# Transformer block: attention beside state-space heads, gated feed-forward, final norm

A Trainium2 kernel in Tile, and a series of changes to it. Each change is traced through the code, then its result is given.

The kernel runs attention and a state-space branch, mixes both into `x1`, and applies a gated feed-forward layer most of whose products use seven-multiplication block schemes, in two halves of 1024 columns. Matrix operands are split into `hi` and `lo` parts, the copy usually on the scalar engine and the subtraction on the vector engine or gpsimd, and `mm3` sums three matmuls in PSUM. In `gate_up_phase`, `Proj` objects run `one`, `two` and `three`, with each `three` delayed into the next object's turn; in `down_phase`, sums go from the PSUM pools `dx` and `dy` into the `acc` tiles, and `End` normalises them and stores `out`. Tile makes the semaphores and the slot waits, while `Ordered` and `Pinned` keep chosen instructions in program order.

## The inputs

The reference program's inputs, by name, type and shape:

~~~text
x: float32 [1, 2048, 1024]
norm_mix_g: float32 [1, 1024]
w_in: float32 [1, 1024, 2048]
ssm_lam_re: float32 [1, 32, 64]
ssm_lam_im: float32 [1, 32, 64]
ssm_log_dt: float32 [1, 32]
ssm_b_re: float32 [1, 32, 64, 16]
ssm_b_im: float32 [1, 32, 64, 16]
ssm_c_re: float32 [1, 32, 16, 64]
ssm_c_im: float32 [1, 32, 16, 64]
ssm_d: float32 [1, 32, 16]
ssm_w_glu: float32 [1, 512, 512]
ssm_b_glu: float32 [1, 512]
attn_rel_bias: float32 [1, 8, 257]
norm_ssm_out_g: float32 [1, 512]
norm_att_out_g: float32 [1, 512]
w_out: float32 [1, 1024, 1024]
norm_ffn_g: float32 [1, 1024]
w_gate: float32 [1, 1024, 2816]
w_up: float32 [1, 1024, 2816]
w_down: float32 [1, 2816, 1024]
norm_final_g: float32 [1024]
~~~

## The kernel

This version passes the check below. Parts that the changes do not touch are left out, as marked.

~~~python
import math
from contextlib import ExitStack
from itertools import chain, cycle, islice
import concourse.bass as bass
import concourse.tile as tile
from concourse import mybir
from concourse.masks import make_identity
F32 = mybir.dt.float32
F32R = mybir.dt.float32r
I32 = mybir.dt.int32
AF = mybir.ActivationFunctionType
ALU = mybir.AluOpType
AX = mybir.AxisListType
P = 128
SEQ, D = 2048, 1024
KT = D // P
DS = 512
NG, CH, NS = 32, 16, 64
NPR = NG // 2
L = 8
NC = SEQ // L
GB, GP = 4, 2
H, HD = 8, 64
SB = 512
NSB = SEQ // SB
FF = 2816
NF = FF // P
HALF = 1024
EPS = 1e-6
LAG = 2
WB = 3
OPEN, GSTART = 119, 122
R1 = 13
SGB = 2
ON_POOL = 2, 5, 7
RA1, RA2 = 2, 12
QS = 4, 5, 6, 7, 0, 1, 2, 3
HTA = -12, -9
HTS = -8, -6
HTP = 2
LIGHT = 0.8
SL = 1
LPH = 2
V0 = 0, 4
DB, XB = 3, 2
SW = 15
CUT = -8, -2, 2, 7, 13, 19, 24
CUTL = -8, -2, 2, 7, 13, 19, 23
ORDER = "sptf"
PINA = True
YL = 8
YX = 9
X1B = 6
TAIL = (0, 512), (512, 256), (768, 256)
MAGIC = 12582912.0
F2 = NF // 2
SB_, CB_, GB_ = 5, 5, 10
DG = 3
DGROUPS = (3, 3, 3, 2), (3, 3, 3)
LATER = 230
TAILF = 9, 10, 20, 21
class Ordered:
    def __init__(self, tc):
        self.tc = tc
    def matmul(self, *a, **b):
        return self.tc.keep_in_program_order(self.tc.nc.tensor.matmul(*a, **b))
    def transpose(self, *a, **b):
        return self.tc.keep_in_program_order(self.tc.nc.tensor.transpose(*a, **b))
class Pinned:
    def __init__(self, tc, eng):
        self.tc, self.eng = tc, eng
    def __getattr__(self, name):
        f = getattr(self.eng, name)
        return lambda *a, **b: self.tc.keep_in_program_order(f(*a, **b))
class K:
    def __init__(self, tc, io):
        self.tc, self.nc, self.io = tc, tc.nc, io
        self.n = 0
        self.te = Ordered(tc)
        self.ta = self.te if PINA else tc.nc.tensor
        self.V, self.A, self.Q = (Pinned(tc, e) for e in (tc.nc.vector, tc.nc.scalar, tc.nc.sync))
    def pk(self):
        return self.tc.alloc_tile_pool(name="pk", bufs=1, side="right", reuse_waits="tile")
    def t(self, pool, tag, shape, dt=F32, **kw):
        self.n += 1
        return pool.tile(list(shape), dt, tag=tag, name=f"{tag}_{self.n}", **kw)
def f32(ap):
    return ap.bitcast(F32)
def newton(k, pool, ps, n, w, V=None):
    V = V or k.nc.vector
    v, f, y, o = (k.t(pool, t, [P, w], bufs=2) for t in ("nv", "nf", "ny", "no"))
    V.tensor_scalar(v[:], ps, 1.0 / n, EPS, op0=ALU.mult, op1=ALU.add)
    V.tensor_copy(f[:], v[:].bitcast(I32))
    V.tensor_scalar(f[:], f[:], -0.5, 1597463007.0, op0=ALU.mult, op1=ALU.add)
    V.tensor_copy(y[:].bitcast(I32), f[:])
    V.tensor_scalar(v[:], v[:], -0.5, None, op0=ALU.mult)
    for a, b in ((y, o), (o, y), (y, o)):
        V.tensor_tensor(f[:], a[:], a[:], op=ALU.mult)
        V.tensor_tensor(f[:], f[:], v[:], op=ALU.mult)
        V.scalar_tensor_tensor(b[:], f[:], 1.5, a[:], op0=ALU.add, op1=ALU.mult)
    return o
def tok_sums(k, te, ps, c, sq):
    for i in range(4):
        te.matmul(ps[:, c + i : c + i + 1], sq[:, i * P : (i + 1) * P], k.ones[:], start=True, stop=True)
def spread(k, te, pb, o, c):
    for i in range(4):
        te.transpose(pb[:, i * P : (i + 1) * P], o[:, c + i : c + i + 1].to_broadcast([P, P]), k.ident[:])
def rstd_steps(k, te, psum, pool, tag, sq, n, out, **kw):
    nt = out.shape[-1] // P
    ps = k.t(psum, *tag, **kw)
    sqs = sq if isinstance(sq, list) else [sq]
    for i in range(nt):
        for m, sq in enumerate(sqs):
            te.matmul(ps[:, i : i + 1], sq[:, i * P : (i + 1) * P], k.ones[:], start=m == 0, stop=m == len(sqs) - 1)
    with k.tc.high_priority():
        o = newton(k, pool, ps[:, :nt], n, nt)
    yield
    pb = k.t(psum, *tag, **kw)
    for i in range(nt):
        te.transpose(pb[:, i * P : (i + 1) * P], o[:, i : i + 1].to_broadcast([P, P]), k.ident[:])
    k.nc.scalar.copy(out, pb[:, : nt * P])
    yield
def mm3(te, out, whi, wlo, xhi, xlo, first, last, **kw):
    te.matmul(out, whi, xhi, start=first, stop=False, **kw)
    te.matmul(out, whi, xlo, start=False, stop=False, **kw)
    te.matmul(out, wlo, xhi, start=False, stop=last, **kw)
def split(k, hi, lo, raw, lo_eng=None, hi_eng=None):
    nc = k.nc
    (hi_eng or nc.scalar).copy(hi, raw)
    (lo_eng or nc.gpsimd).tensor_tensor(lo, raw, f32(hi), op=ALU.subtract)
def ssm_prologue(k, ident, S):
    tc, nc, io = k.tc, k.nc, k.io
    V = nc.vector
    with tc.tile_pool(name="pro", bufs=1) as p:
        lr, li, ld = (k.t(p, n, [P, NPR]) for n in ("lr", "li", "ld"))
        nc.gpsimd.dma_start(lr[:], io["lam_re"])
        nc.gpsimd.dma_start(li[:], io["lam_im"])
        nc.gpsimd.dma_start(ld[:], io["log_dt"])
        br, bi, cr, ci = (k.t(p, n, [P, NPR, CH]) for n in ("br", "bi", "cr", "ci"))
        nc.gpsimd.dma_start(br[:], io["b_re"])
        nc.gpsimd.dma_start(bi[:], io["b_im"])
        nc.gpsimd.dma_start(cr[:], io["c_re"])
        nc.gpsimd.dma_start(ci[:], io["c_im"])
        ddt = k.t(p, "ddt", [CH, NG])
        nc.gpsimd.dma_start(ddt[:], io["ssm_d"])
        yield
        V.tensor_scalar(ci[:], ci[:], -1.0, None, op0=ALU.mult)
        cnt = [0]
        def sm(dt=F32):
            cnt[0] += 1
            return k.t(p, f"s{cnt[0]}", [P, NPR], dt)
# ... lines 152 to 158 left out
        def tt(a, b, op):
            o = sm()
            V.tensor_tensor(o[:], a[:], b[:], op=op)
            return o
        def stt(a, s, b, op0, op1):
            o = sm()
            V.scalar_tensor_tensor(o[:], a[:], s, b[:], op0=op0, op1=op1)
            return o
        def rnd(a, s):
            m = ts(a, s, MAGIC, ALU.mult, ALU.add)
            return ts(m, MAGIC, None, ALU.subtract)
        def poly(r, cs):
            o = ts(r, cs[0], cs[1])
            for c in cs[2:]:
                o = tt(o, r, ALU.mult)
                o = ts(o, c, None, ALU.add)
            return o
        def pow2(kk):
            f = ts(kk, 127.0, 8388608.0, ALU.add, ALU.mult)
            i = sm(I32)
            V.tensor_copy(i[:], f[:])
            return i
# ... lines 181 to 233 left out
            def v(m):
                a = k.t(p, tag + m, [P, w])[:, :n]
                if len(shape) == 3:
                    return a.rearrange("p (a b c) -> p a b c", a=shape[0], b=shape[1])
                return a.rearrange("p (a b) -> p a b", a=shape[0])
# ... lines 239 to 254 left out
        def bc(a, n):
            return a.unsqueeze(2).to_broadcast([P, NPR, n])
# ... lines 257 to 261 left out
        V.tensor_copy(pi[:, :, 1:2], ai[:].unsqueeze(2))
        def extend(tr, ti, base, n, **kw):
            def b(a):
                return a[:, :, base : base + 1].to_broadcast([P, NPR, n])
# ... lines 266 to 271 left out
        def pc(a, qs, n):
            return a[:, qs, :n].unsqueeze(3).to_broadcast([P, 4, n, CH])
        def rc(a, qs):
            return a[:, qs, L - 1 :: -1].unsqueeze(3).to_broadcast([P, 4, L, CH])
        def cc(a, qs, n):
            return a[:, qs].unsqueeze(2).to_broadcast([P, 4, n, CH])
# ... lines 278 to 280 left out
        yield
        def products(out, n, xr, xi, yr, yi, neg):
            ops = (ALU.add, ALU.subtract) if neg else (ALU.subtract, ALU.add)
            t1, t2 = (k.t(p, m, [P, 576])[:, : 64 * n].rearrange("p (a b c) -> p a b c", a=4, b=n) for m in ("cm1", "cm2"))
            for o, op, y1, y2 in ((out[0], ops[0], yr, yi), (out[1], ops[1], yi, yr)):
                k.V.tensor_tensor(t1, xr, y1, op=ALU.mult)
                yield
                k.V.tensor_tensor(t2, xi, y2, op=ALU.mult)
                yield
                k.V.tensor_tensor(o, t1, t2, op=op)
                yield
        def pair(n):
            ts = [k.t(p, f"vw{i}", [P, 576], bufs=4)[:, : 64 * n] for i in range(2)]
            return ts, [t.rearrange("p (a b c) -> p a b c", a=4, b=n) for t in ts]
# ... lines 295 to 350 left out
RING = "hi0x", "lo0x", "hi1x", "lo1x", "hi2x", "lo2x", "xt", "xt"
def u_phase(k, ident, S, aw, front):
    tc, nc, io = k.tc, k.nc, k.io
    with ExitStack() as cx:
        po = cx.enter_context(tc.tile_pool(name="uo", side="right", bufs=1, reuse_waits="tile"))
        p1 = cx.enter_context(tc.tile_pool(name="u1", side="right", bufs=1, reuse_waits="tile"))
        psum = cx.enter_context(tc.tile_pool(name="ups", bufs=6, space=bass.MemoryType.PSUM, reuse_waits="tile"))
        psum2 = cx.enter_context(tc.tile_pool(name="ups2", bufs=2, space=bass.MemoryType.PSUM, reuse_waits="tile"))
# ... lines 359 to 363 left out
        def ring(q):
            return k.t(aw, RING[q], [P, SB], bufs=2 if q > 5 else 1)
        def pair(b, q):
            pool, x = (po, "o") if b % 2 else (aw, "")
            return tuple(k.t(pool, f"{n}{q}{x}", [P, 512], F32R) for n in ("hi", "lo"))
        def load(b):
            xts = [ring(q) for q in range(KT)]
            for q, xt in enumerate(xts):
                Q.dma_start(xt[:], io["xp"][q * P : (q + 1) * P, 2 * b : 2 * b + 2, :].rearrange("p j c -> p (j c)"))
            return xts
# ... lines 374 to 406 left out
        def mm(b, f, ps, q):
            fs = slice(f * P, (f + 1) * P)
            mm3(te, ps[:], wh[:, q, fs], wl[:, q, fs], X[b][q][0][:], X[b][q][1][:], q == 0, q == KT - 1)
        def sums(b):
            ST[b] = newton(k, p1, ST[b][:], D, 4, V)
        def spread_(b):
# ... lines 413 to 417 left out
        def evac(b, f, ps):
            us = k.t(p1, "us", [P, 2, NC], bufs=4)
            V.tensor_tensor(us[:], ps[:].rearrange("p (j c) -> p j c", j=2), pbs[b][:].rearrange("p (j c) -> p j c", j=2), op=ALU.mult)
            nc.gpsimd.dma_start(S["u"][f * P : (f + 1) * P, 2 * b : 2 * b + 2, :], us[:])
        def group(b, f, roots=None):
            ps = k.t(psum, "ps", [P, 512])
            for q in range(KT):
                if q == 4 and roots is not None:
                    spread_(roots)
                mm(b, f, ps, q)
            return ps
        def evacs(b, pss):
            for f in range(4):
                evac(b, f, pss[f])
        pss = [k.t(psum, "ps", [P, 512]) for _ in range(4)]
        pro = ssm_prologue(k, ident, S)
        def do(n):
            for _ in range(n):
                next(pro)
# ... lines 437 to 468 left out
def ssm_unit(k, p, psum, S, b, eng):
    nc = k.nc
    F = GB * CH
    U = k.t(p, "U", [P, GB, NC])
    def load(out, in_):
        ins = nc.sync.dma_start(out, in_)
        if b == 0:
            k.tc.keep_in_program_order(ins)
# ... lines 477 to 488 left out
    X = k.t(p, "X", [P, 2, GP, NC])
# ... lines 490 to 501 left out
    def step(dst, src, e, n):
# ... lines 503 to 509 left out
        eng.tensor_tensor(dst, dst, t2[:, :, :, :n], op=ALU.add)
    def carry(dst, end, i0, n):
        for c in range(2):
            for e in range(2):
# ... lines 514 to 532 left out
    XG = k.XG
# ... lines 534 to 539 left out
    Y = k.t(p, "X", [P, GB, NC])
# ... lines 541 to 551 left out
SSM_N = YL + GP + 7 + 7 + 3 + 4  + YX + GP
class Unit:
    def __init__(self, gen, n, s0, s1, pre=0, done=0, light=1):
        self.gen, self.n, self.s0, self.s1, self.pre, self.done = gen, n, s0, s1, pre, done
        self.room = lambda a, b: sum(light if s % 4 == LPH else 1 for s in range(a, b))
    def advance(self, s):
        if s < self.s0 - self.pre:
            return
        want = 1
# ... lines 561 to 564 left out
        while self.done < want:
            self.done += 1
            if next(self.gen, self) is self:
                self.done = 1 << 30
def att_phase(k, ident, S):
    tc, nc, io = k.tc, k.nc, k.io
    with ExitStack() as cx:
        aw = tc.alloc_tile_pool(name="aw", reuse_waits="tile", bufs=1, side="right")
        hT, vts, qk, keep = {}, {}, {}, {}
        def load_w(sb, n):
            w = k.t(aw, "w", [P, 2, 1024], F32R, bufs=WB)
            if sb == 0:
                raw = k.t(aw, "raw", [P, 1024], bufs=2)
                pin = n in (0, 4)
                (k.Q if pin else nc.sync).dma_start(raw[:], io["w_qk"][n] if n < 8 else io["w_v"][n - 8])
                split(k, w[:, 0], w[:, 1], raw[:], k.V if pin else k.wlo_eng, k.A if pin else None)
                keep[n] = w
            else:
                nc.sync.dma_start(f32(w[:]), S["ws"][n])
            return w[:, 0], w[:, 1]
        def keep_w(n):
            if n in keep:
                (k.Q if n in (0, 4) else nc.sync).dma_start(S["ws"][n], f32(keep.pop(n)[:]))
        def hT_unit(sb, q0=0, q1=KT):
            hi, lo = hT.setdefault(sb, ([], []))
            ts = slice(sb * SB, (sb + 1) * SB)
            xts = {}
            V, A, Q = (k.V, k.A, k.Q) if sb == 0 else (nc.vector, nc.scalar, nc.sync)
            def load(q):
                if q < q1:
                    x = RING[q] if sb == 0 and q < 2 * DB else None
                    xts[q] = k.t(aw, x, [P, SB]) if x else k.t(aw, "xt", [P, SB], bufs=XB)
                    Q.dma_start(xts[q][:], io["xt"][q * P : (q + 1) * P, ts])
            ahead = 2 if sb else KT
            for q in range(q0, q0 + ahead):
                load(q)
            def low(q):
                V.tensor_tensor(lo[q][:], xts[q][:], f32(hi[q][:]), op=ALU.subtract)
            for q in range(q0, q1):
                yield
                load(q + ahead)
                xt = xts[q]
                for v, n in zip(hT[sb], ("hi", "lo")):
                    v.append(k.t(aw, f"{n}{q}x" if q < DB and sb % 2 else f"{n}{q}", [P, SB], F32R))
                V.scalar_tensor_tensor(xt[:], xt[:], k.gm[:, q : q + 1], S["rsn"][:, ts], op0=ALU.mult, op1=ALU.mult)
                A.copy(hi[q][:], xt[:])
                if sb == 0 and q:
                    low(q - 1)
                if sb or q == KT - 1:
                    low(q)
            yield
        def qk_unit(sb, pr):
            ws = [load_w(sb, n) for n in (pr, 4 + pr)]
            yield
            hi, lo = hT[sb]
            if (sb, pr) == (0, 0):
                ts = [[k.t(aw, f"{n}{q}x", [P, SB], F32R) for n, q in (("hi", hh), ("lo", hh), (("hi", "lo")[hh], 2))] for hh in range(2)]
            else:
                ts = [(k.t(aa, "q2h", [P, SB], F32R, bufs=3), k.t(aa, "q2l", [P, SB], F32R, bufs=3), k.t(aa, "k2", [P, 2 * SB], F32R, bufs=3)) for _ in range(2)]
            qk[sb, pr] = ts
            if sb > 0:
                for hh in range(2):
                    nc.sync.dma_start(f32(ts[hh][2][:, :SB]), S["k"][(sb - 1) % 2, 2 * pr + hh])
            both = (sb, pr) == (0, 0)
            pss = []
            for c in range(2):
                if c == 0 or not both:
                    cc = range(2) if both else (c,)
                    pss += [k.t(pfs, "pf", [P, 512]) for _ in cc]
                    for q in range(KT):
                        cs = slice(q * P, (q + 1) * P)
                        for m in cc:
                            wh, wl = ws[m]
                            mm3(k.ta, pss[m][:], wh[:, cs], wl[:, cs], hi[q][:], lo[q][:], q == 0, q == KT - 1)
                            if q == 2:
                                keep_w(4 * m + pr)
                        if q < KT - 1:
                            yield
                ps = pss[c]
                for hh in range(2):
                    q2h, q2l, k2 = ts[hh]
                    a = slice(hh * 64, hh * 64 + 64)
                    o = slice(64 - hh * 64, 128 - hh * 64)
                    if c == 0:
                        nc.scalar.activation(q2h[a, :], ps[a, :], AF.Copy, scale=-0.125)
                        nc.vector.scalar_tensor_tensor(q2l[a, :], ps[a, :], -0.125, f32(q2h[a, :]), op0=ALU.mult, op1=ALU.subtract)
                        nc.sync.dma_start(f32(q2h[o, :]), f32(q2h[a, :]))
                        nc.sync.dma_start(f32(q2l[o, :]), f32(q2l[a, :]))
                    else:
                        nc.scalar.copy(k2[a, -SB:], ps[a, :])
                        nc.vector.tensor_tensor(k2[o, -SB:], ps[a, :], f32(k2[a, -SB:]), op=ALU.subtract)
                        if sb < NSB - 1:
                            nc.sync.dma_start(S["k"][sb % 2, 2 * pr + hh], f32(k2[:, -SB:]))
                yield
        QK_N = 1 + 2 * KT
# ... lines 660 to 684 left out
        V_N = 1 + 4 * 4
# ... lines 686 to 688 left out
        def load_nb(h):
            nb = k.t(aa, "nb", [P, 640], bufs=2)
            nc.sync.dma_start(nb[:], S["nbm"][h])
            return nb
# ... lines 693 to 777 left out
        def operands():
            for _ in hT_unit(0):
                pass
            table()
        pro = u_phase(k, ident, S, aw, (lambda: next(first), operands))
        pfs = cx.enter_context(tc.tile_pool(name="apf", bufs=2, space=bass.MemoryType.PSUM, reuse_waits="tile"))
        pps = k.pro_psum = tc.alloc_tile_pool(name="apro", bufs=6, space=bass.MemoryType.PSUM, reuse_waits="tile")
# ... lines 785 to 791 left out
        pv = cx.enter_context(tc.tile_pool(name="av", reuse_waits="tile", bufs=8))
        aa = cx.enter_context(tc.tile_pool(name="aa", reuse_waits="tile", bufs=1))
        sp = tc.alloc_tile_pool(name="ssm", reuse_waits="tile", bufs=1)
        psum = cx.enter_context(tc.tile_pool(name="aps", bufs=1, space=bass.MemoryType.PSUM, reuse_waits="tile"))
        psum2 = cx.enter_context(tc.tile_pool(name="aps2", bufs=1, space=bass.MemoryType.PSUM, reuse_waits="tile"))
        units = []
        for sb in range(NSB):
            g0 = sb * 32
            C = CUT if sb < NSB - 1 else CUTL
# ... lines 801 to 810 left out
        N = len(steps)
# ... lines 812 to 831 left out
PY, PZ = 8, 1
MIX_N = 17 + PY + PZ
def mix_phase(k, S, bank):
    tc, nc, io = k.tc, k.nc, k.io
    te = k.te
    with ExitStack() as cx:
        rx = ExitStack()
        my = rx.enter_context(tc.tile_pool(name="my", reuse_waits="tile", bufs=1, side="right"))
        mz = rx.enter_context(tc.tile_pool(name="mz", reuse_waits="tile", bufs=1, side="right"))
# ... lines 841 to 844 left out
        BIG = ("big", [P, 1024])
        W, Wg = {}, {}
        def load_wg():
            for q in range(4):
# ... lines 849 to 851 left out
                split(k, wgh[:], wgl[:], raw[:], nc.vector)
        def load_wo(n, pool, tag, **kw):
            raw = k.t(pool, tag, [P, 1024], **kw)
            nc.sync.dma_start(raw[:], io["w_out"][QS[n] * P : (QS[n] + 1) * P, :])
            return raw
        def split_wo(raws):
            for n, q in enumerate(QS):
                W[q] = k.t(mx, f"woh{q}", [P, D], F32R), k.t(mx, f"wol{q}", [P, D], F32R)
                raw = raws[n] if n < len(raws) else load_wo(n, wr, "xt")
                split(k, W[q][0][:], W[q][1][:], raw[:], nc.vector if n % 2 else nc.gpsimd)
# ... lines 862 to 873 left out
        yrs = [None]
        def load(sb, one=False):
            b = B()
            b.o = {}
            yt = k.t(my, "ys", [P, 4, SB], bufs=2)
            b.ys, b.g = [yt[:, f] for f in range(4)], []
            if sb % 2 == 0:
                yrs[0] = k.t(my, "yr", [P, 4, L, 128])
                for f in range(4):
                    nc.sync.dma_start(yrs[0][:, f], S["y"][f * P : (f + 1) * P, :, sb * 64 : sb * 64 + 128])
            yv = b.yr = yrs[0][:, :, :, (sb % 2) * 64 : (sb % 2 + 1) * 64]
            fs = [slice(0, 4)] if one else [slice(f, f + 1) for f in range(4)]
            for s in fs:
                nc.scalar.activation(yt[:, s].rearrange("p f (c j) -> p f c j", j=L), yv[:, s].rearrange("p f j c -> p f c j"), AF.Gelu_apprx_tanh)
            for f in range(4):
                gh, gl = k.t(my, f"gh{f}", [P, SB], F32R), k.t(my, f"gl{f}", [P, SB], F32R)
                split(k, gh[:], gl[:], b.ys[f], nc.vector)
                b.g.append((gh, gl))
            return b
        def load_a(b, sb):
            b.ya = [k.t(mw, f"ya{f}", [P, SB])[:] for f in range(4)]
            for f in range(4):
                nc.sync.dma_start(b.ya[f], S["ya"][sb, f * P : (f + 1) * P])
            b.sqa = squares(b.ya)
        def glu(b, bank, late=False):
            def by8(a):
                return a.rearrange("p (a b) -> p a b", a=L)
# ... lines 901 to 919 left out
        def rstd1(b, c, ps):
            tok_sums(k, te, ps, 0, b.sqs if c else b.sqa)
            with tc.high_priority():
                b.o[c] = newton(k, mz, ps[:, :4], DS, 4)
        def rstd2(b, c, pb):
            for f, (y, g) in enumerate(zip((b.ya, b.ys)[c], (ga, gs)[c : c + 1] * 4)):
                nc.vector.scalar_tensor_tensor(y, y, g[:, f : f + 1], pb, op0=ALU.mult, op1=ALU.mult)
        def big():
            return k.t(psum, *BIG)
# ... lines 929 to 936 left out
        def mixed(b, c):
            for n, (q, y) in enumerate(zip(QS[4 * c : 4 * c + 4], (b.ya, b.ys)[c])):
                mt = k.t(mx, f"m{q}", [P, 2, SB], F32R)
                mh, ml = b.m[q] = mt[:, 0], mt[:, 1]
                split(k, mh, ml, y, nc.gpsimd if n % 2 else nc.vector)
# ... lines 942 to 982 left out
        mw = rx.enter_context(tc.tile_pool(name="mw", reuse_waits="tile", bufs=2, side="right"))
        wr = rx.enter_context(tc.tile_pool(name="wr", reuse_waits="tile", bufs=2, side="right"))
# ... lines 985 to 1000 left out
        def bk():
            nonlocal psum
            psum = k.psum
            return bank() if psum is None else big()
# ... lines 1005 to 1015 left out
        for sb in range(NSB):
# ... lines 1017 to 1030 left out
            for n in range(4):
# ... lines 1032 to 1044 left out
                if (sb, n) == (NSB - 1, 1):
                    rx.close()
                    k.ga1 = tc.alloc_tile_pool(name="ga1", reuse_waits="tile", bufs=1, side="right")
                    k.gr = tc.alloc_tile_pool(name="gr", reuse_waits="tile", bufs=2, side="right")
                    wr = cx.enter_context(tc.tile_pool(name="wr2", reuse_waits="tile", bufs=2, side="right"))
# ... lines 1050 to 1057 left out
EARLY, LATE = (B11, T1, T2, B21, T3), (B22, T4)
PRE0 = {(2, 1): 1, (2, 2): 1, (2, 3): 1, (3, 0): 2, (3, 1): 1}
def in_turn(n, load, first, second):
    for q in range(n + 1):
        if q:
# ... lines 1063 to 1068 left out
def weight_steps(k, S, tile, tile1):
    nc = k.nc
    V = nc.vector
    st = {}
    def put(f, n, a):
        nc.sync.dma_start(S["wc"][f, n], a[:])
    def load(f):
        st[f] = []
        for r, c in ((0, 0), (0, 1), (F2, 0), (F2, 1)):
            a = tile()
            nc.sync.dma_start(a[:], k.io["w_down"][(f + r) * P : (f + r + 1) * P, c * 512 : (c + 1) * 512])
            st[f].append(a)
# ... lines 1081 to 1090 left out
    def second(f):
        a11, _, a12, _, s1 = st.pop(f)
        V.tensor_tensor(a11[:], s1[:], a11[:], op=ALU.subtract)
        put(f, T2, a11)
        V.tensor_tensor(a12[:], a12[:], a11[:], op=ALU.subtract)
        put(f, B22, a12)
# ... lines 1097 to 1099 left out
def pre_steps(k, S, hf, tile, deep, tile1=None):
    nc = k.nc
    V = nc.vector
    t0 = hf * HALF
    st = {}
    def put(q, n, b):
        nc.sync.dma_start(S["hc"][hf, n, :, q], b)
    def load(q):
        st[q] = []
        for r, c in ((0, 0), (0, 1), (4, 0), (4, 1)):
            b = tile()[:]
            ts = slice(t0 + c * 512, t0 + c * 512 + 512)
            nc.sync.dma_start(b, S["x1"][(q + r) * P : (q + r + 1) * P, ts])
            st[q].append((b, q + r, ts))
    def first(q):
# ... lines 1115 to 1117 left out
        for n, b in ((B11, b11), (B21, b21), (B22, b22)):
            put(q, n, b)
        t = (tile1 or tile)()[:]
        V.tensor_tensor(t, b12, b11, op=ALU.subtract)
        put(q, T1, t)
        V.tensor_tensor(b12, b22, b12, op=ALU.subtract)
        put(q, T3, b12)
        st[q].append(t)
    def second(q):
        b11, b12, b21, b22, t = st.pop(q)
        V.tensor_tensor(b22, b22, t, op=ALU.subtract)
        put(q, T2, b22)
        V.tensor_tensor(b21, b21, b22, op=ALU.subtract)
        put(q, T4, b21)
    if deep:
        for q in range(6):
            for d, f in ((2, second), (1, first), (0, load)):
                if 0 <= q - d < 4:
                    f(q - d)
            yield
    else:
        yield from in_turn(4, load, first, second)
def build(k, S, hf, pool, ns):
    hT = {}
    for n in ns:
        hi, lo = hT[n] = tuple(k.t(pool, f"{m}{n}", [P, 4, 512], F32R) for m in ("hi", "lo"))
        with k.tc.high_priority():
            for q in range(4) if hf == 0 else (slice(0, 4),):
                k.nc.sync.dma_start(f32(lo[:, q]), S["hc"][hf, n, :, q])
        for q in range(4):
            split(k, hi[:, q], lo[:, q], f32(lo[:, q]), k.nc.gpsimd if q % 2 else k.nc.vector)
    return hT
def gate_up_phase(k, S):
    tc, nc, io = k.tc, k.nc, k.io
    V, te = nc.vector, k.te
    with ExitStack() as cx:
        ga = cx.enter_context(tc.tile_pool(name="ga", reuse_waits="tile", bufs=1, side="right"))
        gp = cx.enter_context(tc.tile_pool(name="gp", reuse_waits="tile", bufs=4))
        g2 = cx.enter_context(tc.tile_pool(name="g2", reuse_waits="tile", bufs=2))
        gb = cx.enter_context(tc.tile_pool(name="gb", reuse_waits="tile", bufs=1))
        psum = {n: cx.enter_context(tc.tile_pool(name=f"gps{n}", bufs=b, space=bass.MemoryType.PSUM, reuse_waits="tile")) for n, b in (("W", 2), ("X", 3), ("Y", 3))}
        def bank(n):
            return k.t(psum[n], n, [P, 512])
        xr = rstd_steps(k, te, psum["X"], k.mf, ("X", [P, 512]), k.last, D, S["rsn"][:, (NSB - 1) * SB :])
        raws = cycle((k.gr,) * 2 + (g2,) * 2)
        class Proj:
            def __init__(self, hT, w, f, post):
                self.hT, self.post = hT, post
                r0, r1 = (k.t(next(raws), "raw", [P, 1024]) for _ in range(2))
                nc.sync.dma_start(r0[:], w[f])
                nc.sync.dma_start(r1[:], w[f + F2])
                self.a11, self.a12, a21, self.a22 = r0[:, :512], r0[:, 512:], r1[:, :512], r1[:, 512:]
                def s(x, y, op):
                    o = k.t(gb, "S", [P, 512], bufs=SB_)
                    V.tensor_tensor(o[:], x, y, op=op)
                    return o[:]
                self.s1 = s(a21, self.a22, ALU.add)
                self.s2 = s(self.s1, self.a11, ALU.subtract)
                self.s3 = s(self.a11, a21, ALU.subtract)
                self.s4 = s(self.a12, self.s2, ALU.subtract)
            def product(self, n, raw, ps, first):
                c = k.t(gb, "c", [P, 2, 512], F32R, bufs=CB_)
                split(k, c[:, 0], c[:, 1], raw)
                hi, lo = self.hT[n]
                for q in range(4):
                    cs = slice(q * P, (q + 1) * P)
                    mm3(te, ps[:], c[:, 0, cs], c[:, 1, cs], hi[:, q], lo[:, q], first and q == 0, q == 3, skip_group_check=True)
            def keep(self, ps):
                u = k.t(gb, "u", [P, 512], bufs=4)
                nc.scalar.copy(u[:], ps[:])
                return u
            def add(self, u, ps, r, c):
                V.tensor_tensor(u[:], u[:], ps[:], op=ALU.add)
                self.post(u, r, c)
            def one(self):
                self.x, self.y = bank("X"), bank("Y")
                self.product(B11, self.a11, self.x, True)
                self.u1 = self.keep(self.x)
                self.product(T1, self.s1, self.y, True)
            def two(self):
                w = bank("W")
                self.product(T2, self.s2, self.x, False)
                self.u2 = self.keep(self.x)
                self.product(B21, self.a12, w, True)
                self.add(self.u1, w, 0, 0)
                self.product(T3, self.s3, self.x, False)
                u3 = self.keep(self.x)
                self.add(u3, self.y, 1, 1)
            def three(self):
                self.product(B22, self.s4, self.y, False)
                self.add(self.u2, self.y, 0, 1)
                self.product(T4, self.a22, self.x, False)
                self.post(self.x, 1, 0)
# ... lines 1211 to 1213 left out
        for hf in range(2):
            hT = build(k, S, 1, k.ga1, EARLY) if hf else k.hT
            hT.update(build(k, S, hf, ga, LATE))
            for f in range(F2):
                gs = {}
                def gt():
                    return k.t(gb, "g", [P, 512], bufs=GB_)
                def gate(u, r, c, gs=gs):
                    g = gs[r, c] = gt()
                    nc.scalar.activation(g[:], u[:], AF.Silu)
                def up(u, r, c, gs=gs, hf=hf, f=f):
                    g = gs[r, c]
                    V.tensor_tensor(g[:], g[:], u[:], op=ALU.mult)
                    if hf and f + r * F2 in TAILF:
                        nc.sync.dma_start(S["h"][TAILF.index(f + r * F2), :, c * 512 : (c + 1) * 512], g[:])
                        return
                    def put(n, b):
                        nc.sync.dma_start(S["hq"][hf, f, n], b[:])
                    if (r, c) == (0, 0):
                        put(B11, g)
                    elif (r, c) == (1, 1):
                        put(B22, g)
                    elif (r, c) == (0, 1):
                        t1, t2 = gt(), gt()
                        V.tensor_tensor(t1[:], g[:], gs[0, 0][:], op=ALU.subtract)
                        put(T1, t1)
                        V.tensor_tensor(t2[:], gs[1, 1][:], t1[:], op=ALU.subtract)
                        put(T2, t2)
                        V.tensor_tensor(g[:], gs[1, 1][:], g[:], op=ALU.subtract)
                        put(T3, g)
                        gs["t2"] = t2
                    else:
                        put(B21, g)
                        t4 = gt()
                        V.tensor_tensor(t4[:], g[:], gs["t2"][:], op=ALU.subtract)
                        put(T4, t4)
                for w, post in (("w_gate", gate), ("w_up", up)):
                    p = Proj(hT, io[w], f, post)
                    p.one()
                    if before:
                        before.three()
                    p.two()
                    before = p
                    if hf or f > 1:
                        next(pre, None)
                if hf == 0 and f < 2:
                    next(xr)
        before.three()
    k.gr.release()
    k.ga1.release()
def down_phase(k, S):
    tc, nc, io = k.tc, k.nc, k.io
    V, te = nc.vector, k.te
    with ExitStack() as cx:
        fa = cx.enter_context(tc.tile_pool(name="fa", reuse_waits="tile", bufs=1))
        a0, r1, r2, a1 = (cx.enter_context(tc.tile_pool(name=n, reuse_waits="tile", bufs=b, side="right")) for n, b in (("a0", 1), ("r1", 4), ("r2", 6), ("a1", 1)))
        ring = cycle((r1,) * 4 + (r2,) * 6)
        dx, dy = (cx.enter_context(tc.tile_pool(name=n, bufs=4, space=bass.MemoryType.PSUM, reuse_waits="tile")) for n in ("dx", "dy"))
        def bank(pool):
            return k.t(pool, "ps", [P, 512])
        def operand(src, lo_eng, early=False):
            g, n = src.shape[0], src.shape[2]
            t = k.t(next(ring), "hd", [P, 2 * DG * 512], F32R)
            hi, lo = (t[:, m * g * n : (m + 1) * g * n].rearrange("p (g c) -> p g c", g=g) for m in range(2))
            with tc.high_priority() if early else ExitStack():
                nc.sync.dma_start(f32(lo), src.rearrange("g p c -> p g c"))
            split(k, hi, lo, f32(lo), lo_eng)
            return hi, lo
        def group(hf, f0, g, acc, early):
            fs = slice(f0, f0 + g)
            x, y = [bank(dx) for _ in range(4)], None
            for n, on_x, first, r, c in ((B11, 1, 1, 0, 0), (T1, 0, 1, 1, 1), (T2, 1, 0, 0, 1), (B22, 0, 0, 0, 1), (T3, 1, 0, 1, 1), (B21, 0, 1, 0, 0), (T4, 1, 0, 1, 0)):
                h = operand(S["hq"][hf, fs, n], V, early and n in (B11, T1))
                w = operand(S["wc"][fs, n], None, early and n in (B11, T1))
                if n == B11 and f0 == 0:
                    load_acc(hf, acc)
                if not on_x and first:
                    y = [bank(dy) for _ in range(4)]
                for i, ps in enumerate(x if on_x else y):
                    for f in range(g):
                        ic = slice(i * P, (i + 1) * P)
                        mm3(te, ps[:], w[0][:, f, ic], w[1][:, f, ic], h[0][:, f], h[1][:, f], first == 1 and f == 0, f == g - 1, skip_group_check=True)
                    a = acc[i + 4 * r][:, c * 512 : (c + 1) * 512]
                    V.tensor_tensor(a, a, ps[:], op=ALU.add)
        def load_acc(hf, acc):
            for i in range(KT):
                a = k.t((a0, a1)[hf], f"acc{i}", [P, HALF])
                nc.sync.dma_start(a[:], S["x1"][i * P : (i + 1) * P, hf * HALF : (hf + 1) * HALF])
                acc.append(a)
        def down(hs, ds, tiles, acc, t0, tn, end):
            pss = [bank(dy if tiles[0] else dx) for _ in tiles]
            ts = slice(t0, t0 + tn)
            for n, ((hh, hl), (dh, dl)) in enumerate(zip(hs, ds)):
                for i, ps in zip(tiles, pss):
                    ic = slice(i * P, (i + 1) * P)
                    mm3(te, ps[:, :tn], dh[:, 0, ic], dl[:, 0, ic], hh[:, 0, ts], hl[:, 0, ts], n == 0, n == len(hs) - 1)
            for i, ps in zip(tiles, pss):
                V.tensor_tensor(acc[i][:, ts], acc[i][:, ts], ps[:, :tn], op=ALU.add)
                end.square(i)
        class End:
            def __init__(self, hf, acc, t0, tn):
                self.acc, self.n, self.ts, self.out = acc, tn, slice(t0, t0 + tn), slice(hf * HALF + t0, hf * HALF + t0 + tn)
                self.sa = []
            def square(self, i):
                n, m = self.n, (i + 1) % 2 if self.n <= 256 and i > 1 else 0
                if i == 0 or i == 1 and n <= 256:
                    self.sa.append(k.t(fa, "sb", [P, 256]) if i else k.t(k.mf, "sa", [P, 512], bufs=2))
                    nc.scalar.activation(self.sa[i][:, :n], self.acc[i][:, self.ts], AF.Square)
                else:
                    t = k.t(fa, "sg", [P, 512], bufs=2)
                    nc.scalar.activation(t[:, :n], self.acc[i][:, self.ts], AF.Square)
                    (nc.gpsimd if m else nc.vector).tensor_tensor(self.sa[m][:, :n], self.sa[m][:, :n], t[:, :n], op=ALU.add)
            def sums(self):
                self.rs = k.t(fa, "rs", [P, 512])
                self.r = rstd_steps(k, k.te, dy, fa, ("ps", [P, 512]), self.sa, D, self.rs[:, : self.n])
                next(self.r)
                for i in ON_POOL:
                    v = self.acc[i][:, self.ts]
                    nc.scalar.activation(v, v, AF.Copy, scale=k.go[:, i : i + 1])
            def products(self):
                next(self.r)
                for i, a in enumerate(self.acc):
                    v = a[:, self.ts]
                    if i in ON_POOL:
                        nc.gpsimd.tensor_tensor(v, v, self.rs[:, : self.n], op=ALU.mult)
                    else:
                        nc.vector.scalar_tensor_tensor(v, v, k.go[:, i : i + 1], self.rs[:, : self.n], op0=ALU.mult, op1=ALU.mult)
                    nc.sync.dma_start(io["out"][i * P : (i + 1) * P, self.out], a[:, self.ts])
        ends = []
        for hf in range(2):
            acc = []
            f0 = 0
            for n, g in enumerate(DGROUPS[hf]):
                group(hf, f0, g, acc, (hf, n) == (0, 0))
                f0 += g
                if n in (0, 1):
                    for e in ends:
                        (e.sums, e.products)[n]()
            if hf == 0:
                ends = [End(hf, acc, t, 512) for t in (0, 512)]
                for e in ends:
                    for i in range(KT):
                        e.square(i)
        hs, ds = zip(*((operand(S["h"][m : m + 1], V), operand(S["wt"][m : m + 1], None)) for m in range(4)))
        last = None
        for t0, tn in TAIL:
            if t0 == 512:
                last.sums()
            e = End(1, acc, t0, tn)
            for i in (0, 4):
                down(hs, ds, range(i, i + 4), acc, t0, tn, e)
                if t0 > 512 and i == 0:
                    last.sums()
                if t0 > 512 and i == 4 or t0 == 512 and i == 0:
                    last.products()
            last = e
        last.sums()
        last.products()
def block_kernel(tc, io, phases="pusamf"):
    nc = tc.nc
    k = K(tc, io)
    k.ssm_eng, k.wlo_eng = nc.gpsimd, nc.vector
    with ExitStack() as cx:
        dram = cx.enter_context(tc.tile_pool(name="dram", bufs=1, space=bass.MemoryType.DRAM))
        cp = cx.enter_context(tc.tile_pool(name="const", bufs=1))
        k.t(cx.enter_context(tc.tile_pool(name="edge", bufs=1, side="right")), "edge", [P, 56])
        def pp():
            return tc.tile_pool(name="psum", bufs=4, space=bass.MemoryType.PSUM, reuse_waits="tile")
        S = {
            "u": k.t(dram, "u", [DS, L, NC]), "y": k.t(dram, "y", [DS, L, NC]),
            "ya": k.t(dram, "ya_s", [NSB, DS, SB]), "x1": k.t(dram, "x1", [D, SEQ]),
            "k": k.t(dram, "ks", [2, H, P, SB]), "nbm": k.t(dram, "nbms", [H, P, 640]), "nb": k.t(dram, "nbs", [H, 768]),
            "bst": k.t(dram, "bsts", [4, P, 8 * P]), "v": k.t(dram, "vs", [NPR, 2, 2, NS, 9 * CH]),
            "hc": k.t(dram, "hc", [2, 7, P, 4, 512]), "h": k.t(dram, "hs", [4, P, HALF]), "ws": k.t(dram, "wss", [12, P, 2, 1024]),
            "hq": k.t(dram, "hq", [2, F2, 7, P, 512]), "wc": k.t(dram, "wc", [F2, 7, P, 512]), "wt": k.t(dram, "wt", [4, P, HALF]),
            "bb": k.t(dram, "bbs", [NPR, 2, 2, NS, CH]), "kt": k.t(dram, "kts", [CH, NG, 2, P]),
        }
        k.psum = None
        k.names = {n: a.tensor.name for n, a in S.items()}
        ident = k.t(cp, "ident", [P, P])
# ... lines 1394 to 1401 left out
        with tc.tile_pool(name="nbp", bufs=1) as p:
# ... lines 1403 to 1406 left out
        with tc.tile_pool(name="powers", bufs=1) as p:
# ... lines 1408 to 1410 left out
        with tc.tile_pool(name="mf", reuse_waits="tile", bufs=1) as mf:
            with pp() as psum, tc.tile_pool(name="mx", reuse_waits="tile", bufs=1) as mx:
# ... lines 1413 to 1421 left out
    def pairs(v):
        return np.ascontiguousarray(v.reshape(NPR, 2, NS, -1).transpose(1, 2, 0, 3).reshape(P, NPR, -1))
    def cols(v):
        return np.ascontiguousarray(v.reshape(-1, P).T)
    def blocks(v, r, c):
        v = v.reshape(v.shape[0] // r, r // P, P, -1, c).transpose(0, 3, 2, 1, 4)
        return v.reshape(-1, P, r // P * c)
# ... lines 1429 to 1442 left out
def kernel(**inputs):
# ... lines 1444 to 1448 left out
    for name, a in layout(inputs).items():
        arrays[f"in_{name}"] = a
        io[name] = nc.dram_tensor(f"in_{name}", a.shape, mybir.dt.from_np(a.dtype), kind="ExternalInput").ap()
    io["out"] = nc.dram_tensor("out", (D, SEQ), F32, kind="ExternalOutput").ap()
# ... lines 1453 to 1457 left out
~~~

## The check

Each version is built for the chip and then run in the instruction-level simulator with its race detector on. The run must end, and the outputs must be finite and agree with the reference within bounds. A version can fail by a data race (a PSUM bank conflict among them), a semaphore race, a deadlock, NaN or inf, wrong values, a read of memory that it has not written, or a refusal by the build. The simulator fills memory that was never written with NaN and refuses most reads of bytes that still belong to an earlier tile. Tile gives a tile its slot at its first write; tiles of one tag take their slots in the order in which the code first writes them, while other ready work may be reordered; a deadlock over slots is found when the kernel is built.

## Change 1, to the kernel above

~~~diff
--- before.py
+++ after.py
@@ -1282,11 +1282,13 @@
         def group(hf, f0, g, acc, early):
             fs = slice(f0, f0 + g)
             x, y = [bank(dx) for _ in range(4)], None
+            loaded = []
             for n, on_x, first, r, c in ((B11, 1, 1, 0, 0), (T1, 0, 1, 1, 1), (T2, 1, 0, 0, 1), (B22, 0, 0, 0, 1), (T3, 1, 0, 1, 1), (B21, 0, 1, 0, 0), (T4, 1, 0, 1, 0)):
                 h = operand(S["hq"][hf, fs, n], V, early and n in (B11, T1))
-                w = operand(S["wc"][fs, n], None, early and n in (B11, T1))
-                if n == B11 and f0 == 0:
-                    load_acc(hf, acc)
+                w = operand(S["wc"][fs, n], V if early else None, early and n in (B11, T1))
+                if f0 == 0 and n != B22 and (r, c) not in loaded:
+                    loaded.append((r, c))
+                    load_acc(hf, acc, r, c)
                 if not on_x and first:
                     y = [bank(dy) for _ in range(4)]
                 for i, ps in enumerate(x if on_x else y):
@@ -1295,15 +1297,17 @@
                         mm3(te, ps[:], w[0][:, f, ic], w[1][:, f, ic], h[0][:, f], h[1][:, f], first == 1 and f == 0, f == g - 1, skip_group_check=True)
                     a = acc[i + 4 * r][:, c * 512 : (c + 1) * 512]
                     V.tensor_tensor(a, a, ps[:], op=ALU.add)
-        def load_acc(hf, acc):
-            for i in range(KT):
-                a = k.t((a0, a1)[hf], f"acc{i}", [P, HALF])
-                nc.sync.dma_start(a[:], S["x1"][i * P : (i + 1) * P, hf * HALF : (hf + 1) * HALF])
-                acc.append(a)
-        def down(hs, ds, tiles, acc, t0, tn, end):
+        def load_acc(hf, acc, r, c):
+            if not acc:
+                acc += [k.t((a0, a1)[hf], f"acc{i}", [P, HALF]) for i in range(KT)]
+            for i in range(4 * r, 4 * r + 4):
+                nc.sync.dma_start(acc[i][:, c * 512 : (c + 1) * 512], S["x1"][i * P : (i + 1) * P, hf * HALF + c * 512 : hf * HALF + (c + 1) * 512])
+        def down(hs, ds, tiles, acc, t0, tn, end, mid=None):
             pss = [bank(dy if tiles[0] else dx) for _ in tiles]
             ts = slice(t0, t0 + tn)
             for n, ((hh, hl), (dh, dl)) in enumerate(zip(hs, ds)):
+                if n == 2 and mid:
+                    mid()
                 for i, ps in zip(tiles, pss):
                     ic = slice(i * P, (i + 1) * P)
                     mm3(te, ps[:, :tn], dh[:, 0, ic], dl[:, 0, ic], hh[:, 0, ts], hl[:, 0, ts], n == 0, n == len(hs) - 1)
@@ -1357,15 +1361,11 @@
         hs, ds = zip(*((operand(S["h"][m : m + 1], V), operand(S["wt"][m : m + 1], None)) for m in range(4)))
         last = None
         for t0, tn in TAIL:
-            if t0 == 512:
-                last.sums()
             e = End(1, acc, t0, tn)
             for i in (0, 4):
-                down(hs, ds, range(i, i + 4), acc, t0, tn, e)
-                if t0 > 512 and i == 0:
+                down(hs, ds, range(i, i + 4), acc, t0, tn, e, last and i and last.products)
+                if last and i == 0:
                     last.sums()
-                if t0 > 512 and i == 4 or t0 == 512 and i == 0:
-                    last.products()
             last = e
         last.sums()
         last.products()
~~~

In `down_phase` the change loads `acc` by quadrant before first use, moves the early `w` low split to the vector engine, and runs `last.products` inside `down` as `mid`. Two things are to be checked: whether `pb` in `rstd_steps` can get a `dy` bank while `down` holds its `pss`, and whether every quadrant of `acc` is loaded before `group` first adds to it.

`down` with `i` equal to 4 takes `pss` from `dy`, a pool with `bufs=4`. The matmuls of `n` 0 write all four, so at `n == 2`, where `mid()` is called, no `dy` slot is free. Each is released by `V.tensor_tensor(acc[i][:, ts], acc[i][:, ts], ps[:, :tn], op=ALU.add)`, after the matmuls of `n` 3.

`mid` is `last.products`, whose `next(self.r)` reaches `pb = k.t(psum, *tag, **kw)` with `psum` equal to `dy`. The first `te.transpose` into `pb` needs a fifth slot. `k.te` is an `Ordered`, so the matmuls of `n` 2 and 3 stand behind that transpose. The transpose waits for an add, the add for those matmuls, and those matmuls for the transpose. The circle first closes at `t0` 512, since `last` is None at 0.

For `acc`, `B11` loads quadrant (0, 0), `T1` (1, 1), `T2` (0, 1) and `T4` (1, 0), each ahead of its own add. `B22`, `T3` and `B21` find theirs loaded. That place holds, and the build stops on the slots.

Verdict: it deadlocks.

Result: the version deadlocked.

~~~text
DeadlockException: Deadlock detected!
Tile ps_3598_20106 (needed by I-20107, InstMatmult from kernel.py::68) is waiting for a slot of tag 'ps' of pool 'dy' (bufs=4); all of that tag's slots are held by ps_3594_20078, ps_3595_20079, ps_3596_20080, ps_3597_20081.
If the tiles on a line above must be live at the same time, raise bufs= for their tag or give some of them another tag.
  line 1453, in kernel: with tile.TileContext(nc) as tc:
~~~

## Change 2, to the kernel above

~~~diff
--- before.py
+++ after.py
@@ -105,7 +105,7 @@
 def spread(k, te, pb, o, c):
     for i in range(4):
         te.transpose(pb[:, i * P : (i + 1) * P], o[:, c + i : c + i + 1].to_broadcast([P, P]), k.ident[:])
-def rstd_steps(k, te, psum, pool, tag, sq, n, out, **kw):
+def rstd_steps(k, te, psum, pool, tag, sq, n, out, then=None, **kw):
     nt = out.shape[-1] // P
     ps = k.t(psum, *tag, **kw)
     sqs = sq if isinstance(sq, list) else [sq]
@@ -115,7 +115,7 @@
     with k.tc.high_priority():
         o = newton(k, pool, ps[:, :nt], n, nt)
     yield
-    pb = k.t(psum, *tag, **kw)
+    pb = k.t(then or psum, *tag, **kw)
     for i in range(nt):
         te.transpose(pb[:, i * P : (i + 1) * P], o[:, i : i + 1].to_broadcast([P, P]), k.ident[:])
     k.nc.scalar.copy(out, pb[:, : nt * P])
@@ -1282,11 +1282,13 @@
         def group(hf, f0, g, acc, early):
             fs = slice(f0, f0 + g)
             x, y = [bank(dx) for _ in range(4)], None
+            loaded = []
             for n, on_x, first, r, c in ((B11, 1, 1, 0, 0), (T1, 0, 1, 1, 1), (T2, 1, 0, 0, 1), (B22, 0, 0, 0, 1), (T3, 1, 0, 1, 1), (B21, 0, 1, 0, 0), (T4, 1, 0, 1, 0)):
                 h = operand(S["hq"][hf, fs, n], V, early and n in (B11, T1))
-                w = operand(S["wc"][fs, n], None, early and n in (B11, T1))
-                if n == B11 and f0 == 0:
-                    load_acc(hf, acc)
+                w = operand(S["wc"][fs, n], V if early else None, early and n in (B11, T1))
+                if f0 == 0 and n != B22 and (r, c) not in loaded:
+                    loaded.append((r, c))
+                    load_acc(hf, acc, r, c)
                 if not on_x and first:
                     y = [bank(dy) for _ in range(4)]
                 for i, ps in enumerate(x if on_x else y):
@@ -1295,15 +1297,17 @@
                         mm3(te, ps[:], w[0][:, f, ic], w[1][:, f, ic], h[0][:, f], h[1][:, f], first == 1 and f == 0, f == g - 1, skip_group_check=True)
                     a = acc[i + 4 * r][:, c * 512 : (c + 1) * 512]
                     V.tensor_tensor(a, a, ps[:], op=ALU.add)
-        def load_acc(hf, acc):
-            for i in range(KT):
-                a = k.t((a0, a1)[hf], f"acc{i}", [P, HALF])
-                nc.sync.dma_start(a[:], S["x1"][i * P : (i + 1) * P, hf * HALF : (hf + 1) * HALF])
-                acc.append(a)
-        def down(hs, ds, tiles, acc, t0, tn, end):
+        def load_acc(hf, acc, r, c):
+            if not acc:
+                acc += [k.t((a0, a1)[hf], f"acc{i}", [P, HALF]) for i in range(KT)]
+            for i in range(4 * r, 4 * r + 4):
+                nc.sync.dma_start(acc[i][:, c * 512 : (c + 1) * 512], S["x1"][i * P : (i + 1) * P, hf * HALF + c * 512 : hf * HALF + (c + 1) * 512])
+        def down(hs, ds, tiles, acc, t0, tn, end, mid=None):
             pss = [bank(dy if tiles[0] else dx) for _ in tiles]
             ts = slice(t0, t0 + tn)
             for n, ((hh, hl), (dh, dl)) in enumerate(zip(hs, ds)):
+                if n == 2 and mid:
+                    mid()
                 for i, ps in zip(tiles, pss):
                     ic = slice(i * P, (i + 1) * P)
                     mm3(te, ps[:, :tn], dh[:, 0, ic], dl[:, 0, ic], hh[:, 0, ts], hl[:, 0, ts], n == 0, n == len(hs) - 1)
@@ -1313,7 +1317,7 @@
         class End:
             def __init__(self, hf, acc, t0, tn):
                 self.acc, self.n, self.ts, self.out = acc, tn, slice(t0, t0 + tn), slice(hf * HALF + t0, hf * HALF + t0 + tn)
-                self.sa = []
+                self.sa, self.then = [], dx if hf else None
             def square(self, i):
                 n, m = self.n, (i + 1) % 2 if self.n <= 256 and i > 1 else 0
                 if i == 0 or i == 1 and n <= 256:
@@ -1325,7 +1329,7 @@
                     (nc.gpsimd if m else nc.vector).tensor_tensor(self.sa[m][:, :n], self.sa[m][:, :n], t[:, :n], op=ALU.add)
             def sums(self):
                 self.rs = k.t(fa, "rs", [P, 512])
-                self.r = rstd_steps(k, k.te, dy, fa, ("ps", [P, 512]), self.sa, D, self.rs[:, : self.n])
+                self.r = rstd_steps(k, k.te, dy, fa, ("ps", [P, 512]), self.sa, D, self.rs[:, : self.n], self.then)
                 next(self.r)
                 for i in ON_POOL:
                     v = self.acc[i][:, self.ts]
@@ -1357,15 +1361,11 @@
         hs, ds = zip(*((operand(S["h"][m : m + 1], V), operand(S["wt"][m : m + 1], None)) for m in range(4)))
         last = None
         for t0, tn in TAIL:
-            if t0 == 512:
-                last.sums()
             e = End(1, acc, t0, tn)
             for i in (0, 4):
-                down(hs, ds, range(i, i + 4), acc, t0, tn, e)
-                if t0 > 512 and i == 0:
+                down(hs, ds, range(i, i + 4), acc, t0, tn, e, last and i and last.products)
+                if last and i == 0:
                     last.sums()
-                if t0 > 512 and i == 4 or t0 == 512 and i == 0:
-                    last.products()
             last = e
         last.sums()
         last.products()
~~~

The change loads `acc` by quadrant, runs `last.products` inside `down` as `mid`, and lets `rstd_steps` take `pb` from `dx` for the second half. Two things are to be checked: whether `pb` can get a `dx` bank while `down` holds its `pss` in `dy`, and whether every quadrant of `acc` is loaded before `group` first adds to it.

At `mid()` the `pss` of `down` with `i` equal to 4 fill all four `dy` banks. For an `End` with `hf` 1, `self.then` is `dx`, so `pb = k.t(then or psum, *tag, **kw)` asks for one of four `dx` banks. The preceding `down` with `i` equal to 0 used those, and each is released by that call's `V.tensor_tensor`, which depends on no matmul behind the transposes. The `ps` that `last.sums()` takes from `dy` is released by `newton`, also ahead. So no wait points at later PE work. The sums open in `dy` are safe too: the Trainium skill's PSUM page confines the clearing of written-bits to the 2 KiB bank written, and `[P, 512]` float32 is exactly one bank.

`load_acc` fills 512 columns of each of the tiles `acc[4 * r]` to `acc[4 * r + 3]`. `B11` calls it for (0, 0), `T1` for (1, 1), `T2` for (0, 1) and `T4` for (1, 0), each before the add of the same turn. `B22`, `T3` and `B21` follow in quadrants already loaded, so all four are covered in both halves.

Verdict: it passes the check.

Result: the version passed the check.

## Change 3, on top of change 2

~~~diff
--- before.py
+++ after.py
@@ -1306,8 +1306,6 @@
             pss = [bank(dy if tiles[0] else dx) for _ in tiles]
             ts = slice(t0, t0 + tn)
             for n, ((hh, hl), (dh, dl)) in enumerate(zip(hs, ds)):
-                if n == 2 and mid:
-                    mid()
                 for i, ps in zip(tiles, pss):
                     ic = slice(i * P, (i + 1) * P)
                     mm3(te, ps[:, :tn], dh[:, 0, ic], dl[:, 0, ic], hh[:, 0, ts], hl[:, 0, ts], n == 0, n == len(hs) - 1)
@@ -1317,7 +1315,7 @@
         class End:
             def __init__(self, hf, acc, t0, tn):
                 self.acc, self.n, self.ts, self.out = acc, tn, slice(t0, t0 + tn), slice(hf * HALF + t0, hf * HALF + t0 + tn)
-                self.sa, self.then = [], dx if hf else None
+                self.sa = []
             def square(self, i):
                 n, m = self.n, (i + 1) % 2 if self.n <= 256 and i > 1 else 0
                 if i == 0 or i == 1 and n <= 256:
@@ -1329,7 +1327,7 @@
                     (nc.gpsimd if m else nc.vector).tensor_tensor(self.sa[m][:, :n], self.sa[m][:, :n], t[:, :n], op=ALU.add)
             def sums(self):
                 self.rs = k.t(fa, "rs", [P, 512])
-                self.r = rstd_steps(k, k.te, dy, fa, ("ps", [P, 512]), self.sa, D, self.rs[:, : self.n], self.then)
+                self.r = rstd_steps(k, k.te, dy, fa, ("ps", [P, 512]), self.sa, D, self.rs[:, : self.n], dx)
                 next(self.r)
                 for i in ON_POOL:
                     v = self.acc[i][:, self.ts]
~~~

The change removes the `mid` call from the body of `down`, drops `self.then`, and has every `End` take the second bank of `rstd_steps` from `dx`. Two things are to be checked: whether `products` runs for every `End` so that all columns of `out` are written, and whether `pb` can get a `dx` bank between the groups of the second half.

`down` still takes `mid`, and the tail still passes `last and i and last.products`, but the two lines that called it are gone. For the ends of the second half `products` is therefore reached only by the call after the loop over `TAIL`, where `last` is the `End` of (768, 256). The ends of (0, 512) and (512, 256) run `sums` and nothing more. `products` holds the `nc.sync.dma_start` into `io["out"]`, so of the second half only local columns 768 to 1023 are stored. Columns 1024 to 1791 of `out` are never written, in all 1024 rows. The first-half ends do store, through `(e.sums, e.products)[n]()`.

For them `pb` now comes from `dx` after the second call of `group`. The four `x` banks of that call are last read by the adds of `T4`, which need no later matmul, and each `pb` is released by `k.nc.scalar.copy(out, pb[:, : nt * P])`. That place holds, so the build goes through.

Memory never written is NaN in the simulator, and those 768 columns of the output stay so.

Verdict: it produces NaN or inf.

Result: the version produced NaN or inf.

~~~text
output 0 (1, 2048, 1024): relative error nan (under 2e-2 is asked for); farthest at (0, 1024, 0): nan for 0.6068568825721741; 786432 of 2097152 elements are not finite
~~~

## Change 4, on top of change 2

~~~diff
--- before.py
+++ after.py
@@ -1317,7 +1317,7 @@
         class End:
             def __init__(self, hf, acc, t0, tn):
                 self.acc, self.n, self.ts, self.out = acc, tn, slice(t0, t0 + tn), slice(hf * HALF + t0, hf * HALF + t0 + tn)
-                self.sa, self.then = [], dx if hf else None
+                self.sa = []
             def square(self, i):
                 n, m = self.n, (i + 1) % 2 if self.n <= 256 and i > 1 else 0
                 if i == 0 or i == 1 and n <= 256:
@@ -1329,7 +1329,7 @@
                     (nc.gpsimd if m else nc.vector).tensor_tensor(self.sa[m][:, :n], self.sa[m][:, :n], t[:, :n], op=ALU.add)
             def sums(self):
                 self.rs = k.t(fa, "rs", [P, 512])
-                self.r = rstd_steps(k, k.te, dy, fa, ("ps", [P, 512]), self.sa, D, self.rs[:, : self.n], self.then)
+                self.r = rstd_steps(k, k.te, dy, fa, ("ps", [P, 512]), self.sa, D, self.rs[:, : self.n], dx)
                 next(self.r)
                 for i in ON_POOL:
                     v = self.acc[i][:, self.ts]
~~~

The change drops `self.then` and has every `End`, those of the first half included, take the second bank of `rstd_steps` from `dx`. Two things are to be checked: whether both first-half ends can get a `dx` bank for `pb` between two calls of `group`, and whether `pb` in the tail gets a `dx` bank while `down` holds its `pss`.

The first-half ends run `products` after `group` with `n` equal to 1. That call's four `x` banks in `dx` are last read by the adds of `T4`, which depend on no matmul behind the transposes on `k.te`. The two `pb` tiles need two of the four slots. Each is released by `k.nc.scalar.copy(out, pb[:, : nt * P])` into `rs`. The single `rs` slot passes to the second end once the first end's multiplications have read it, and they need no later matmul. The next `group` then finds four `dx` banks.

In the tail, `mid()` runs inside `down` with `i` equal to 4, whose `pss` fill the four `dy` banks. The `dx` banks belong to the preceding `down` with `i` equal to 0 and are released by its adds, again from earlier matmuls, so `pb` gets one. `ps` in `sums` stays in `dy` and is released by `newton`, which needs no matmul into the four `pss`. After the loop the last `products` finds `dx` free in the same manner, and every `End` stores its columns once.

Verdict: it passes the check.

Result: the version passed the check.
